# A change to a kernel

A Trainium2 kernel in Tile. Each change is traced through the code before it is run; then its result is given, and at the end why.

## The inputs

From the reference program:

~~~python
D_MODEL = 1024
BATCH = 1
SEQ = 256
DEPTH = 2
N_EVEN = (DEPTH + 1) // 2
N_ODD = DEPTH // 2
A_QK_DIM = 64
A_V_DIM = 2 * A_QK_DIM
A_WIDTH = D_MODEL // 2
A_HEADS = A_WIDTH // A_V_DIM
ROPE_DIM = A_QK_DIM // 4
ROPE_THETA = 500000.0
Q_BLOCK = 128
B_WIDTH = D_MODEL // 2
B_HEADS = 8
B_HEAD_DIM = B_WIDTH // B_HEADS
CONV_WIDTH = 4
LRU_C = 8.0
IN_WIDTH = 3 * A_WIDTH + 2 * B_WIDTH
POOL_WINDOWS = (2, 4, 8, 16)
POOL_GROUPS = len(POOL_WINDOWS)
POOL_GROUP_DIM = D_MODEL // POOL_GROUPS
FFN_DIM = 2816
N_EXPERTS = 8
TOP_K = 2
EXPERT_DIM = 3584
NORM_EPS = 1e-6
SUBLN_EPS = 1e-5
kernel_name = "hybrid_diffattn_rglru_pool_moe"
~~~

The reference program's inputs, by name, type and shape:

~~~text
x: float32 [1, 256, 1024]
ln_mix_even: float32 [1, 1024]
w_in_even: float32 [1, 1024, 2560]
lam_q1: float32 [1, 64]
lam_k1: float32 [1, 64]
lam_q2: float32 [1, 64]
lam_k2: float32 [1, 64]
subln_g: float32 [1, 128]
conv_w: float32 [1, 4, 512]
conv_b: float32 [1, 512]
rg_wa: float32 [1, 8, 64, 64]
rg_ba: float32 [1, 8, 64]
rg_wx: float32 [1, 8, 64, 64]
rg_bx: float32 [1, 8, 64]
rg_lam: float32 [1, 512]
w_out_even: float32 [1, 1024, 1024]
ln_ffn_even: float32 [1, 1024]
ffn_wg: float32 [1, 1024, 2816]
ffn_wu: float32 [1, 1024, 2816]
ffn_wd: float32 [1, 2816, 1024]
ln_mix_odd: float32 [1, 1024]
pool_w: float32 [1, 4, 256, 256]
pool_scale: float32 [1, 1024]
ln_ffn_odd: float32 [1, 1024]
router_w: float32 [1, 1024, 8]
moe_wg: float32 [1, 8, 1024, 3584]
moe_wu: float32 [1, 8, 1024, 3584]
moe_wd: float32 [1, 8, 3584, 1024]
final_g: float32 [1024]
~~~

## The kernel

This version passes the check below. Parts that the changes do not touch are left out, as marked.

~~~python
import math
from contextlib import ExitStack
import numpy as np
import concourse.bass as bass
import concourse.tile as tile
from concourse import mybir
from concourse._compat import with_exitstack
F32 = mybir.dt.float32
F32R = mybir.dt.float32r
BF16 = mybir.dt.bfloat16
I32 = mybir.dt.int32
U32 = mybir.dt.uint32
AF = mybir.ActivationFunctionType
OP = mybir.AluOpType
AX = mybir.AxisListType
P = 128
S = 256
D = 1024
KD = D // P
NT = S // P
W = 2048
H = 4
FFN = 2816
FC = FFN // 256
E = 8
ED = 3584
# ... lines 27 to 33 stand in the diff
HALLEY = math.sqrt(3 / 8)
LAM_INIT = 0.8 - 0.6 * math.exp(-0.3 * 0)
C_MASK, C_TRI, C_ONE, C_IOTA, C_ROPE, C_BAND = 0, 128, 256, 384, 512, 576
NB = 3 * 4 * P
C_END = C_BAND + NB
# ... lines 39 to 46 stand in the diff
    act, dve, pool, pe, sp = nc.scalar, nc.vector, nc.gpsimd, nc.tensor, nc.sync
    ctx.enter_context(tc.manual_schedule())
    keep = ctx.enter_context(tc.tile_pool(name="keep", bufs=1))
    raws = ctx.enter_context(tc.tile_pool(name="raws", bufs=RA))
    halves = ctx.enter_context(tc.tile_pool(name="halves", bufs=HB))
    ps = ctx.enter_context(tc.tile_pool(name="ps", bufs=1, space=bass.MemoryType.PSUM))
    def bank(tag, name):
        return ps.tile([P, 512], F32, tag=tag, name=name, bufs={"acc": 4, "gu": 3, "tp": 1}[tag])
    h = keep.tile([P, NT, D], F32, name="h")
    cs = keep.tile([P, C_BAND], F32, name="cs")
    pr = keep.tile([P, Q_END], F32, name="pr")
    act.dma_start(pr, prm)
    sp.dma_start(h[:, :, 0:512], x.rearrange("(t p) d -> p t d", p=P)[:, :, 0:512])
    ident = pr[:, Q_ID:Q_ID + P]
    junk = keep.tile([P, D // 2], BF16, name="junk")
    warm = keep.tile([P, 2], F32, name="warm")
    pool.memset(warm, 0.0)
    dve.memset(junk, 0.0)
    act.activation(warm, warm, AF.Copy)
    def keep_warm(n, src):
        b = bank("gu", "warm")
        for _ in range(n):
            pe.matmul(b[:, 0:src.shape[-1]], src[:, 0:P], src, start=True, stop=True)
    keep_warm(WARM[2], junk)
# ... lines 71 to 78 left out
    for n in range(E * EC + 1):
        if n < E * EC:
# ... lines 81 to 83 left out
    raw, split, at = {}, {}, {"load": 0, "piece": 0}
    slots = [raws] * RA
    class Again:
        def __init__(self, t):
            self.t = t
        def tile(self, *a, **k):
            return self.t
    def more_slots(new):
        slots[:0] = new
    def load_to(n):
        while at["load"] < min(n, len(order)):
# ... lines 95 to 100 left out
            for a in range(cut):
                if i == 0 and a:
                    sp.dma_start(h[:, :, 512:1024], x.rearrange("(t p) d -> p t d", p=P)[:, :, 512:1024])
                s_ = slice(a * W // cut, (a + 1) * W // cut)
# ... lines 105 to 109 left out
    def split_half(i, a, eng=None):
        if i >= len(order) or (i, a) in split:
            return
        s_ = slice(a * W // 2, (a + 1) * W // 2)
        r = raw[i][:, s_]
        hi, lo = split[i, a] = [halves.tile([P, W // 2], F32R, tag=tag, name=f"{tag}{i}{a}") for tag in ("hi", "lo")]
        act.activation(hi, r, AF.Copy)
        (eng or (pool if on_pool(i, a) else dve)).tensor_tensor(lo, r, hi.bitcast(F32), op=OP.subtract)
# ... lines 118 to 120 left out
    def run_quarters(parts, splits, jobs, eng):
        for q, mms in enumerate(parts):
# ... lines 123 to 126 left out
            for job in jobs.get(q + 0.5, ()):
# ... lines 128 to 131 left out
    def run_piece(products, jobs=None, when=(0, 2), eng=None):
        i = at["piece"]
        at["piece"] += 1
        width, mms = products
        mms = mms(blocks(i, width))
        n = len(mms) // 4
        load_to(i + 1 + len(slots))
        run_quarters([mms[q * n:(q + 1) * n] for q in range(4)], {q: [(i + 2, a)] for a, q in enumerate(when)}, jobs or {}, eng)
    def run_two(products, jobs):
        i = at["piece"]
        at["piece"] += 2
        m = [mms(blocks(i + j, width)) for j, (width, mms) in enumerate(products)]
        n = len(m[0]) // 2
        load_to(i + 1 + len(slots))
        run_quarters([m[j][a * n:(a + 1) * n] for a in range(2) for j in range(2)],
                     {2 * j + a: [(i + 2 + j, a)] for j in range(2) for a in range(2)}, jobs, None)
    def halve(dh, dl, src, scale=None):
        if scale is None:
            act.activation(dh, src, AF.Copy)
            dve.tensor_sub(dl, src, dh.bitcast(F32))
        else:
            act.activation(dh, src, AF.Copy, scale=scale)
            dve.scalar_tensor_tensor(dl, src, scale, dh.bitcast(F32), op0=OP.mult, op1=OP.subtract)
    nwt = keep.tile([P, 2, 8], F32, name="nwt")
    def rstd_steps(dst, v_):
        t_ = nwt[:, 1, 0:v_.shape[-1]]
        return [lambda: dve.tensor_scalar(dst.bitcast(I32), v_.bitcast(I32), -0.5, float(0x5F1FFFF9), op0=OP.mult, op1=OP.add),
                lambda: dve.scalar_tensor_tensor(t_, dst, -0.703952253, dst, op0=OP.mult, op1=OP.mult),
                lambda: dve.tensor_mul(t_, t_, v_),
                lambda: dve.scalar_tensor_tensor(dst, t_, 0.703952253 * 2.38924456, dst, op0=OP.add, op1=OP.mult),
                lambda: dve.scalar_tensor_tensor(t_, dst, HALLEY, dst, op0=OP.mult, op1=OP.mult),
                lambda: dve.tensor_mul(t_, t_, v_),
                lambda: dve.scalar_tensor_tensor(t_, t_, -1.25 / HALLEY, t_, op0=OP.add, op1=OP.mult),
                lambda: dve.scalar_tensor_tensor(dst, t_, 1.875, dst, op0=OP.add, op1=OP.mult)]
# ... lines 166 to 174 stand in the diff
    def finish_rs():
        for step in rs_steps():
            step()
    def new_xt(name):
        return [keep.tile([P, KD, S], F32R, tag="x" + p, name=name + p, bufs=2) for p in "hl"]
    def transpose_pair(kk):
        b = bank("gu", f"xt{kk}").rearrange("p (k s) -> p k s", k=2)
        for k2 in range(2):
            for t in range(NT):
                k = 2 * kk + k2
                pe.transpose(b[:, k2, t * P:(t + 1) * P], h[:, t, k * P:(k + 1) * P], ident)
        return b
    def halve_pair(kk, b, dst, gain, between=None):
        ks = [(2 * kk + k2, b[:, k2, :]) for k2 in range(2)]
        for k, src in ks:
            act.activation(dst[0][:, k, :], src, AF.Copy, scale=gain[:, k:k + 1])
        for k, src in ks:
            dve.scalar_tensor_tensor(dst[1][:, k, :], src, gain[:, k:k + 1], dst[0][:, k, :].bitcast(F32),
                                     op0=OP.mult, op1=OP.subtract)
# ... lines 194 to 197 left out
    rsr = keep.tile([P, S], F32, name="rsr")
    def rs_row_a(p):
        rows_["dg"] = p.tile([P, NT, P], F32, tag="dg", name="dg", bufs=1)
        for t in range(NT):
            dve.tensor_scalar(rows_["dg"][:, t, :], ident, rs[:, t:t + 1], None, op0=OP.mult)
    def rs_row_b():
        b = bank("tp", "rsr")
        for t in range(NT):
            pe.matmul(b[:, t * P:(t + 1) * P], cs[:, C_ONE:C_ONE + P], rows_["dg"][:, t, :], start=True, stop=True)
        act.activation(rsr, b[:, 0:S], AF.Copy)
    load_to(2)
    rows_ = {}
    with tc.tile_pool(name="mix", bufs=1) as mx:
# ... lines 211 to 222 left out
        for kk in range(2):
# ... lines 224 to 238 left out
        st = mx.tile([P, 8, 4], F32, name="st")
# ... lines 240 to 297 left out
        def conv(ch):
            act.activation(cv[:, ch, :], xb[:, ch, 4:], AF.Identity, bias=pr[:, Q_CB + ch:Q_CB + ch + 1],
                           scale=pr[:, Q_CW + 12 + ch:Q_CW + 13 + ch])
# ... lines 301 to 338 left out
        def rope(t, a):
            r0 = C_ROPE + t * 32
# ... lines 341 to 380 left out
        def scores_c(g):
            t, h0, hs = GROUPS[g]
            nk = (t + 1) * P
            for i in range(hs):
                e = es[t, h0 + i] = mx.tile([P, 2, S], F32, name="ex", bufs=4)
                for m in range(2):
                    c = 4 * m + h0 + i
                    act.activation(e[:, m, 0:nk], sb[g][m][:, i * nk:(i + 1) * nk], AF.Exp, bias=nmx[:, t, c:c + 1],
                                   scale=0.125, accum_out=sums[:, t, c:c + 1])
# ... lines 390 to 421 left out
        def values_b(t):
            for hd in range(H):
                act.activation(junk[:, 0:P], ob[t][:, hd * P:(hd + 1) * P], AF.Square,
                               accum_out=nrm[:, 0, 4 * t + hd:4 * t + hd + 1])
# ... lines 426 to 450 left out
        F = lambda f, *a: (lambda: f(*a))
# ... lines 452 to 455 left out
        bq = [bank("acc", f"q{t}") for t in range(NT)]
        run_piece(tokens(bq, 0), {0: [F(xb_out, 0, x0[0][:, 0:S]), F(xb_out, 1, x0[1][:, 0:S])],
                                  1: [F(conv, 0), F(xb_out, 2, x1[:, 0, :]), F(xb_out, 3, x1[:, 1, :])],
                                  2: [F(conv, 1)], 2.5: [prepare_more, prepare_b], 3: [F(conv, 2)]})
        run_piece(tokens(bq, 1), {0: [F(conv, 3)], 2: [F(gates_a, 0, 0)], 2.5: [prepare_c], 3: [F(gates_b, 0, 0)]})
        bk = [bank("acc", f"k{t}") for t in range(NT)]
        run_piece(tokens(bk, 0), {0: [F(qk_out, bq, 0, 0), F(rope, 0, 0), F(qk_out, bq, 0, 1), F(rope, 1, 0),
# ... lines 463 to 465 left out
        run_piece(tokens(bk, 1), {1: [F(qkT_a, 0, 0)], 2: [F(qkT_a, 0, 1), F(qkT_b, 0, 0)], 3: [F(qkT_b, 0, 1), lru_b]})
        g0, g1 = ch_bank("g0"), ch_bank("g1")
        run_piece(channels(g0), {0: [F(qk_out, bk, 1, 0), F(rope, 0, 1), F(qk_out, bk, 1, 1), F(rope, 1, 1)], 1: [lru_c],
                                 3: [lru_d, F(qkT_a, 1, 0)]})
        run_piece(channels(g1), {0: [F(qkT_a, 1, 1), F(qkT_b, 1, 0), F(qkT_b, 1, 1), F(gb_a, g0[:, 0, :], 0), F(gb_a, g0[:, 1, :], 1)],
                                 1: [F(gb_b, 0)],
                                 2: [F(scores_a, 0), F(gb_b, 1)], 3: [F(scores_b, 0)]})
        bv = [bank("acc", f"v{t}") for t in range(NT)]
        run_piece(tokens(bv, 0), {0: [F(gb_a, g1[:, 0, :], 2), F(gb_a, g1[:, 1, :], 3)], 0.5: [F(scores_a, 1), F(scores_c, 0)],
                                  1: [F(scores_b, 1)], 2.5: [F(scores_c, 1), F(scores_d, 0)], 3: [F(scores_a, 2)]})
        run_piece(tokens(bv, 1), {0: [F(weights_a, 0), F(scores_b, 2)],
                                  0.5: [F(scores_c, 2), F(scores_d, 1), F(weights_b, 0, dve.tensor_copy)],
                                  1: [F(gb_b, 2)], 2.5: [F(scores_d, 2), F(gb_b, 3)]})
        late_jobs[0] = {0: [F(weights_a, 1), F(v_out, bv, 0), F(v_out, bv, 1)], 1: [F(weights_b, 1, act.copy), F(weights_a, 2)],
                        2: [F(values_a, 0), F(weights_b, 2, act.copy)], 3: [F(values_b, 0), F(values_a, 1)]}
        late_jobs[1] = {0: [F(values_b, 1), values_c], 2: [F(values_d, 0), F(values_d, 1)],
                        3: [F(outT_a, 0), F(outT_a, 1), F(outT_b, 0), F(outT_b, 1)]}
        acc, het = {}, {}
        def out_products(pc):
            if pc == 0:
                for n in range(2):
                    for t in range(NT):
                        acc[t, n] = bank("acc", f"wo{t}{n}")
            k0 = (4, 6, 0, 2)[pc]
            return 512, lambda w: [(acc[t, n], mt[t_][:, k0 + k, t * P:(t + 1) * P], w(2 * n + k)[u],
                                    pc == 0 and k == 0 and i == 0, pc == 3 and k == 1 and i == 2)
                                   for n in range(2) for t in range(NT) for k in range(2) for i, (u, t_) in enumerate(PARTS)]
        for pc in range(2):
# ... lines 494 to 502 stand in the diff
        dve.tensor_add(hv, hv, acc[t, n])
    def norm_pair(kk, gain, dst, between=()):
        halve_pair(kk, transpose_pair(kk), dst, gain, between)
    run_piece(out_products(2))
# ... lines 507 to 514 stand in the diff
    cnt = late.tile([P, E], F32, name="cnt")
    most = late.tile([P, 1], I32, name="most")
# ... lines 517 to 543 stand in the diff
        i8 = iota[:, 0:E]
        for t in range(NT):
            dve.tensor_tensor(lower[:, t], i8.rearrange("p (a b) -> p a b", a=1).to_broadcast([P, E, E]),
                              i8.rearrange("p (a b) -> p a b", b=1).to_broadcast([P, E, E]), op=OP.is_lt)
    def scale_pool(a):
        v_ = raw[MOE0 - 1][:, a * W // 2:(a + 1) * W // 2].rearrange("p (g k c) -> p g k c", g=2, k=2)
        for k in range(2):
            pool.tensor_tensor(v_[:, :, k, :], v_[:, :, k, :], rows_["ps"][:, a], op=OP.mult)
    def gate_up(bs, first):
        if first:
            return P, lambda w: [(bs[g], w(2 * k + g)[u], xt[t_][:, k, :], k == 0 and i == 0, k == KD - 1 and i == 2)
                                 for k4 in range(2) for g in range(2) for i, (u, t_) in enumerate(PARTS)
                                 for k in range(4 * k4, 4 * k4 + 4)]
        return P, lambda w: [(bs[g], w(KD * g + k)[u], xt[t_][:, k, :], k == 0 and i == 0, k == KD - 1 and i == 2)
                             for g in range(2) for i, (u, t_) in enumerate(PARTS) for k in range(KD)]
    def down(c):
        ht = het.pop(c)
        if c == 0:
            for n in range(2):
                for t in range(NT):
                    acc[t, n] = bank("acc", f"dn{t}{n}")
        return 512, lambda w: [(acc[t, n], ht[t_][:, k, t * P:(t + 1) * P], w(2 * n + k)[u], c == 0 and k == 0 and i == 0,
                                c == FC - 1 and k == 1 and i == 2)
                               for n in range(2) for t in range(NT) for k in range(2) for i, (u, t_) in enumerate(PARTS)]
    def hidden(j, bs, eng=pool):
        c, k = divmod(j, 2)
        if k == 0:
            het[c] = [work.tile([P, 2, S], F32R, name=n, bufs=2) for n in ("heth", "hetl")]
        th_, tl_ = het[c]
        gu = work.tile([P, 2, S], F32, name="gu_", bufs=1)
        sg = work.tile([P, S], F32, name="sg", bufs=1)
        he = work.tile([P, S], F32, name="he", bufs=1)
        for g in range(2):
            dve.tensor_tensor(gu[:, g, :], bs[g], rsr, op=OP.mult)
        act.activation(sg, gu[:, 0, :], AF.Silu)
        eng.tensor_tensor(he, sg, gu[:, 1, :], op=OP.mult)
        act.activation(th_[:, k, :], he, AF.Copy)
        eng.tensor_tensor(tl_[:, k, :], he, th_[:, k, :].bitcast(F32), op=OP.subtract)
# ... lines 582 to 584 left out
    first = [[bank("acc", f"gu{j}{g}")[:, 0:S] for g in range(2)] for j in range(2)]
    run_two([gate_up(bs, True) for bs in first],
            {0: [load_late], 1: [F(norm_pair, 2, lnf, xt), F(norm_pair, 3, lnf, xt)], 1.5: [F(squares, 0)], 2.5: [F(squares, 1)],
             3.5: [finish_rs, F(rs_row_a, work)]})
    for j in range(2, 2 * FC):
        b = bank("gu", f"gu{j}")
        bs = [b[:, g * S:(g + 1) * S] for g in range(2)]
        if j == 2:
            jobs = {2: [rs_row_b], 3.5: [F(hidden, 0, first[0], dve)]}
        elif j == 3:
            jobs = {0.5: [F(hidden, 1, first[1], dve)], 2.5: [F(hidden, 2, prev)]}
        else:
            jobs = {0.5: [F(hidden, j - 1, prev)]}
        if j == 5:
            jobs[1] = [bands]
        if j == 2 * FC - 1:
            jobs[2] = [F(scale_pool, 0), F(scale_pool, 1)]
        run_piece(gate_up(bs, False), jobs)
        prev = bs
        if j == 2 * FC - 1:
            more_slots([Again(keep.tile([P, W], F32, tag="xl", name="spare", bufs=2))])
        if j % 2:
            run_piece(down(j // 2 - 1), {0: [F(hidden, j, bs, dve)]} if j == 2 * FC - 1 else None)
    xp = new_xt("xp")
    lno = pr[:, Q_LNO:Q_LNO + 8]
    steps = rs_steps()
    run_piece(down(FC - 1), {1.5: [F(add_half, 0, 0)], 2: [F(squares, 0, (0,))], 2.5: [F(add_half, 0, 1)],
                             3: [F(squares, 0, (1,)), F(add_half, 1, 0), F(squares, 1, (0,))]}, (0,), pool)
    tb = [transpose_pair(kk) for kk in range(2)]
    add_half(1, 1)
    tb.append(transpose_pair(2))
    halve_pair(0, tb[0], xp, lno)
    squares(1, (1,))
    halve_pair(1, tb[1], xp, lno, steps)
    halve_pair(2, tb[2], xp, lno, steps)
    for step in steps:
# ... lines 621 to 628 stand in the diff
            pz[t, n] = bank("acc", f"pw{t}{n}")
    pool_products = 256, lambda w: [(pz[t, n][:, g2 * 256:(g2 + 1) * 256], xp[t_][:, 4 * n + 2 * g2 + k2, t * P:(t + 1) * P],
                                     w(4 * n + 2 * g2 + k2)[u], k2 == 0 and i == 0, k2 == 1 and i == 2)
                                    for n in range(2) for t in range(NT) for g2 in range(2) for k2 in range(2)
                                    for i, (u, t_) in enumerate(PARTS)]
    def mixed_out(t, n):
        ns = slice(n * 512, (n + 1) * 512)
        halve(hh[:, t, ns], hl[:, t, ns], pz[t, n], rs[:, t:t + 1])
    def band(t, n):
        b = pd[t, n] = bank("acc", f"pd{t}{n}")
        for g2 in range(2):
            g = 2 * n + g2
            gs = slice(g * 256, (g + 1) * 256)
            if t == 0:
                terms = ((bah[:, 0, g, :], hh[:, 0, gs]), (bah[:, 0, g, :], hl[:, 0, gs]), (bal[:, g, :], hh[:, 0, gs]))
            else:
                terms = ((bah[:, 1, g, :], hh[:, 0, gs]), (bah[:, 1, g, :], hl[:, 0, gs]),
                         (bah[:, 2, g, :], hh[:, 1, gs]), (bah[:, 2, g, :], hl[:, 1, gs]))
            for i, (l, r) in enumerate(terms):
                pe.matmul(b[:, g2 * 256:(g2 + 1) * 256], l, r, start=i == 0, stop=i == len(terms) - 1)
    def band_out(t, n):
        hv = h[:, t, n * 512:(n + 1) * 512]
# ... lines 651 to 696 stand in the diff
    dve.tensor_tensor(ahead[:, :, :, 1, :], other, own, op=OP.is_gt)
    dve.tensor_tensor(ahead[:, :, :, 0, :], ahead[:, :, :, 0, :], lower, op=OP.mult)
    dve.tensor_reduce(rank, ahead, axis=AX.XY, op=OP.add)
    dve.tensor_scalar(mskb, rank, 1.5, None, op0=OP.is_lt)
    pp_ = bank("acc", "pos")
    pe.matmul(pp_[:, 0:E], trib[:, 0, :], mskb[:, 0, :], start=True, stop=True)
    pe.matmul(pp_[:, E:2 * E], trib[:, 1, :], mskb[:, 0, :], start=True, stop=False)
    pe.matmul(pp_[:, E:2 * E], trib[:, 0, :], mskb[:, 1, :], start=False, stop=True)
    for t in range(NT):
# ... lines 706 to 713 stand in the diff
        dve.tensor_scalar(sgn, rank, 0.0, 2.0, op0=OP.is_equal, op1=OP.mult)
        dve.tensor_sub(sgn, sgn, mskb)
        dve.tensor_mul(tmp8, sgn, lg)
        dve.tensor_reduce(gt[:, 0], tmp8, axis=AX.X, op=OP.add)
        dve.tensor_mul(gt[:, 0], gt[:, 0], rs)
    def slot_scalars_b():
        act.activation(gt[:, 1], gt[:, 0], AF.Tanh, scale=0.5)
        one8 = cs[:, C_ONE:C_ONE + E]
        for t in range(NT):
            dve.tensor_scalar(sc4[:, t, :, 0], one8, rs[:, t:t + 1], None, op0=OP.mult)
        for t in range(NT):
            dve.scalar_tensor_tensor(sc4[:, t, :, 1], one8, rs[:, t:t + 1], sc4[:, t, :, 0].bitcast(F32), op0=OP.mult, op1=OP.subtract)
        for t in range(NT):
            dve.scalar_tensor_tensor(cmb[:, t, :], sgn[:, t, :], gt[:, 1, t:t + 1], mskb[:, t, :], op0=OP.mult, op1=OP.add)
        for t in range(NT):
            dve.tensor_scalar(tmp8[:, t, :], cmb[:, t, :], rs[:, t:t + 1], 0.5, op0=OP.mult, op1=OP.mult)
        dve.tensor_copy(sc4[:, :, :, 2], tmp8)
        dve.tensor_sub(sc4[:, :, :, 3], tmp8, sc4[:, :, :, 2].bitcast(F32))
    def counted():
# ... lines 733 to 784 stand in the diff
    def down_products(bs, ht, first, last):
        return 512, lambda w: [(bs[j], ht[t_][:, k, :], w(2 * j + k)[u], first and k == 0 and i == 0, last and k == 1 and i == 2)
                               for j in range(2) for k in range(2) for i, (u, t_) in enumerate(PARTS)]
    def expert_down(n):
        e, c = divmod(n, EC)
        if c == 0:
            ycc[e] = [bank("acc", f"y{e}{i}") for i in range(2)]
# ... lines 792 to 799 stand in the diff
        b = bank("tp", f"mt{n}").rearrange("p (k s) -> p k s", k=4)
        for k2 in range(2):
            pe.transpose(b[:, k2, :], het[n][:, k2 * P:(k2 + 1) * P], ident)
        het[n] = b
    def expert_hidden_c(n):
        b = het[n]
        het[n] = [work.tile([P, 2, P], F32R, name=t_, bufs=2) for t_ in ("heth", "hetl")]
        halve(*het[n], b[:, 0:2, :])
# ... lines 808 to 817 stand in the diff
    N = E * EC
    last = len(order) - 1
    for n in range(N):
        e, c = divmod(n, EC)
        jobs = [{}, {}, {}]
        def do(piece, q, f, *a):
            jobs[piece].setdefault(q, []).append(F(f, *a))
        if n == 0:
            for kk in range(2, 4):
                do(0, 0, gather_b, 0, kk)
                do(0, 0, gather_c, 0, kk)
            do(0, 1, finish_rs)
            do(0, 2.5, slot_scalars_a)
            do(1, 0.5, slot_scalars_b)
        if n == 1:
            do(0, 1, slots_b, 0)
            do(0, 1.5, expert_hidden_a, 0, e, prev)
            do(1, 1, expert_hidden_b, 0)
            do(1, 2, expert_hidden_c, 0)
        elif n:
# ... lines 838 to 844 stand in the diff
            do(1, 1, scatter_b, e - 1, 0, 0)
            do(1, 3, scatter_b, e - 1, 0, 1)
            do(2, 1, scatter_a, e - 1, 1, ycc[e - 1][1])
# ... lines 848 to 867 stand in the diff
            do(2, 3, expert_hidden_c, n)
            do(2, 3, split_half, last, 0)
            do(2, 3, split_half, last, 1)
        if n:
            run_piece(expert_down(n - 1), jobs[2])
        prev = b
    e = E - 1
    def norm_out(scattered=lambda j, t: None):
        hg = raws.tile([P, W], F32, tag="raw", name="ho").rearrange("p (t d) -> p t d", t=NT)
        for j in range(2):
# ... lines 878 to 885 stand in the diff
            for t in range(NT):
                if t:
                    act.activation(hg[:, t, js], hg[:, t, js], AF.Copy, scale=rs[:, t:t + 1])
                else:
                    dve.tensor_scalar(hg[:, t, js], hg[:, t, js], rs[:, t:t + 1], None, op0=OP.mult)
                sp.dma_start(out[t * P:(t + 1) * P, js], hg[:, t, js])
    rows_["fg"] = raws.tile([P, W], F32, tag="raw", name="fg")[:, 0:D]
    sp.dma_start(rows_["fg"], row[:, R_FG:R_FG + D].to_broadcast([P, D]))
    run_piece(expert_down(N - 1), {2.5: [F(scatter_a, e, 0, ycc[e][0], halves)]})
    scatter_a(e, 1, ycc[e][1], halves)
    norm_out(lambda j, t: scatter_b(e, j, t))
    def whole(src, width):
        r = raws.tile([P, W], F32, tag="raw", name="over")
        sp.dma_start(r, src)
        n = W // 2 // width
        parts = []
        for a in range(2):
            s_ = slice(a * W // 2, (a + 1) * W // 2)
            hi, lo = (halves.tile([P, W // 2], F32R, tag=tag, name="over" + tag) for tag in ("hi", "lo"))
            act.activation(hi, r[:, s_], AF.Copy)
            dve.tensor_tensor(lo, r[:, s_], hi.bitcast(F32), op=OP.subtract)
            parts.append((hi, lo))
        return lambda b: [x_[:, b % n * width:(b % n + 1) * width] for x_ in parts[b // n]]
    def run(products, src):
        width, mms = products
# ... lines 911 to 940 stand in the diff
                run(expert_gate_up(b, xe[0], a), m_gu[(e * EC + c) * 2 + a])
            expert_hidden_a(0, 0, b)
            expert_hidden_b(0)
            expert_hidden_c(0)
            bs = [bank("acc", f"yo{j}") for j in range(2)]
            run(down_products(bs, het.pop(0), True, True), m_dn[e * EC + c])
            for j in range(2):
                dve.tensor_add(y[:, j], y[:, j], bs[j])
        for j in range(2):
            scatter_a(0, j, y[:, j])
            for t in range(NT):
                scatter_b(0, j, t)
    many = nc.values_load(most[0:1, 0:1], min_val=0, max_val=S)
    with tc.If(many > P):
        with tc.For_i(0, E, 1) as e_:
            rest_of(e_)
        norm_out()
def constants():
    c = np.zeros((P, C_END), np.float32)
    i = np.arange(P)
    c[:, C_MASK:C_MASK + P] = np.where(i[None, :] <= i[:, None], 0.0, NEG)
# ... lines 962 to 964 left out
    inv = np.float32(500000.0) ** (-np.arange(0, 16, 2, dtype=np.float32) / np.float32(16))
    for t in range(NT):
        ang = ((i + t * P).astype(np.float32)[:, None] * inv[None, :]).astype(np.float32)
        co, si = np.cos(ang), np.sin(ang)
        c[:, C_ROPE + 32 * t:C_ROPE + 32 * t + 32] = np.concatenate([co, co, -si, si], 1)
    src, dst = np.arange(S)[:, None], np.arange(S)[None, :]
    bands = [[], [], []]
    for w in WINDOWS:
        inside = (src <= dst) & (src > dst - w)
        a = inside / np.minimum(dst + 1, w) - (src == dst)
        for i, (r, q) in enumerate(((0, 0), (0, P), (P, P))):
            bands[i].append(a[r:r + P, q:q + P])
    c[:, C_BAND:C_END] = np.concatenate(sum(bands, []), 1)
    return c
def cols(a, n):
    return np.asarray(a).reshape(n, P).T
def rows(w, k):
    kt = w.shape[0] // P
    return w.reshape(kt // k, k, P, w.shape[1]).transpose(0, 2, 1, 3).reshape(kt // k, P, -1)
def wide_rows(w):
    return w.reshape(-1, 2, P, 2, 512).transpose(0, 2, 3, 1, 4).reshape(-1, P, W)
def channel_pairs(w):
    return w.reshape(KD, P, -1, 2, P).transpose(2, 1, 3, 0, 4).reshape(-1, P, W)
def by_row(w):
    return w.reshape(-1, P, 2, KD, P).transpose(0, 1, 3, 2, 4).reshape(-1, P, W)
def layout(i):
    g = {k: np.asarray(v) for k, v in i.items()}
    prm = np.concatenate([cols(g["ln_mix_even"], 8), cols(g["ln_ffn_even"], 8), cols(g["ln_mix_odd"], 8),
# ... lines 993 to 999 stand in the diff
        for c in range(4):
            for k in range(2):
                gate[64 * k:64 * k + 64, c, n, 64 * k:64 * k + 64] = w[2 * c + k]
    wi = g["w_in_even"][0]
    q, k, v, xb, gb = (wi[:, 512 * n:512 * n + 512] for n in range(5))
    w_in = np.concatenate([by_row(channel_pairs(xb)[:1]), channel_pairs(xb)[1:]] + [rows(w, 4) for w in (q, k)]
                          + [channel_pairs(gb), rows(v, 4)], 0)
    w_out = wide_rows(g["w_out_even"][0])[[2, 3, 0, 1]]
    def pair(a, b):
        n = a.shape[-1] // 256
        both = np.stack([a.reshape(2, 4, P, n, 256), b.reshape(2, 4, P, n, 256)], 4)
        return both.transpose(3, 0, 2, 1, 4, 5).reshape(2 * n, P, W)
    both = np.stack([g[n][0].reshape(KD, P, 2 * FC, P) for n in ("ffn_wg", "ffn_wu")], 0)
    w_gu = both.transpose(3, 2, 0, 1, 4).reshape(2 * FC, P, W)
    w_gu = np.concatenate([by_row(w_gu[:2]), w_gu[2:]], 0)
    w_dn = wide_rows(g["ffn_wd"][0])
    w_pool = g["pool_w"][0].reshape(4, 2, P, 256).transpose(2, 0, 1, 3).reshape(1, P, W)
    m_gu = np.concatenate([pair(g["moe_wg"][0, e], g["moe_wu"][0, e]) for e in range(E)], 0)
    m_dn = wide_rows(g["moe_wd"][0].reshape(E * ED, D))
    rtr = g["router_w"][0].reshape(KD, P, E).transpose(1, 0, 2)
    r = {"x": g["x"][0], "cst": constants(), "prm": prm, "row": row, "gate": gate, "rtr": rtr, "w_in": w_in,
         "w_out": w_out, "w_gu": w_gu, "w_dn": w_dn, "w_pool": w_pool, "m_gu": m_gu, "m_dn": m_dn}
    return {k: np.ascontiguousarray(v) for k, v in r.items()}
def kernel(**inputs):
# ... lines 1024 to 1027 left out
    for name, a in layout(inputs).items():
        arrays[f"in_{name}"] = a
        args.append(nc.dram_tensor(f"in_{name}", a.shape, mybir.dt.from_np(a.dtype), kind="ExternalInput").ap())
    o = nc.dram_tensor("out_0", (S, D), F32, kind="ExternalOutput").ap()
# ... lines 1032 to 1034 left out
    return np.asarray(r.results[0]["out_0"]).reshape(1, S, D)
~~~

## The check

Each version is built for the chip and then run in the instruction-level simulator with its race detector on. The run must end, and the outputs must be finite and agree with the reference within bounds. A version can fail by a data race, a semaphore race, a deadlock, NaN or inf, wrong values, a read of memory that it has not written, or a refusal by the build. The simulator fills memory that was never written with NaN and refuses most reads of bytes that still belong to an earlier tile. Tile gives a tile its slot at its first write; tiles of one tag take their slots in the order in which the code first writes them, while other ready work may be reordered; a deadlock over slots is found when the kernel is built.

## Change 1, to the kernel above

~~~diff
--- before.py
+++ after.py
@@ -27,7 +27,7 @@
 EC = ED // 256
 WINDOWS = (2, 4, 8, 16)
 NEG = -1.0e30
-RA, RB, RC, HB = 5, 3, 2, 5
+RA, RB, HB = 5, 5, 5
 WARM = (10, 8, 8)
 MOE0 = 10 + 4 + 3 * FC + 1
 PARTS = ((0, 0), (0, 1), (1, 0))
@@ -39,8 +39,8 @@
 Q_LNE, Q_LNF, Q_LNO, Q_LNR, Q_SUB, Q_CW, Q_CB, Q_BA, Q_BX, Q_LAM = 0, 8, 16, 24, 32, 33, 49, 53, 57, 61
 Q_ID = 65
 Q_END = Q_ID + P
-R_OG, R_FG, R_PS, R_LQ = 0, D, 2 * D, 3 * D
-R_END = 3 * D + 256
+R_FG, R_PS, R_LQ = 0, D, 2 * D
+R_END = 2 * D + 256
 @with_exitstack
 def hybrid_kernel(ctx, tc, x, cst, prm, row, gate, rtr, w_in, w_out, w_gu, w_dn, w_pool, m_gu, m_dn, out):
     nc = tc.nc
@@ -166,9 +166,9 @@
     ssq = keep.tile([P, NT, 2], F32, name="ssq")
     rs = keep.tile([P, NT], F32, name="rs")
     idb = keep.tile([P, P], BF16, name="idb")
-    def squares(j, ts=range(NT)):
+    def squares(j, ts=range(NT), src=h):
         for t in ts:
-            act.activation(junk, h[:, t, j * 512:(j + 1) * 512], AF.Square, scale=1.0 / 32, accum_out=ssq[:, t, j:j + 1])
+            act.activation(junk, src[:, t, j * 512:(j + 1) * 512], AF.Square, scale=1.0 / 32, accum_out=ssq[:, t, j:j + 1])
     def rs_steps():
         v_ = nwt[:, 0, 0:NT]
         return [lambda: dve.scalar_tensor_tensor(v_, ssq[:, :, 0], 1e-6, ssq[:, :, 1], op0=OP.add, op1=OP.add)] + rstd_steps(rs, v_)
@@ -494,9 +494,8 @@
             run_piece(out_products(pc), late_jobs[pc])
     late = ctx.enter_context(tc.tile_pool(name="late", bufs=1))
     rawb = ctx.enter_context(tc.tile_pool(name="rawb", bufs=RB))
-    work_ctx, mid_ctx = ExitStack(), ExitStack()
+    work_ctx = ExitStack()
     work = work_ctx.enter_context(tc.tile_pool(name="work", bufs=2))
-    mid = mid_ctx.enter_context(tc.tile_pool(name="mid", bufs=1, side="right"))
     xt = new_xt("xf")
     def add_half(n, t):
         hv = h[:, t, n * 512:(n + 1) * 512]
@@ -507,8 +506,6 @@
     lnf = pr[:, Q_LNF:Q_LNF + 8]
     run_piece(out_products(3), {2.5: [F(add_half, 0, 0)], 3: [F(add_half, 0, 1), F(norm_pair, 0, lnf, xt)]})
     norm_pair(1, lnf, xt)
-    hh = late.tile([P, NT, D], F32R, name="hh")
-    hl = late.tile([P, NT, D], F32R, name="hl")
     rt_ = late.tile([P, 7, NT, E], F32, name="rt_")
     lg, rank, cmb, pos, off, tmp8, sgn = (rt_[:, i] for i in range(7))
     gt = late.tile([P, 3, NT], F32, name="gt")
@@ -517,27 +514,24 @@
     mskb = late.tile([P, NT, E], BF16, name="mskb")
     sc4 = late.tile([P, NT, E, 4], F32R, name="sc4")
     iota = cs[:, C_IOTA:C_IOTA + P]
-    trib = mid.tile([P, 2, P], BF16, name="trib")
-    ahead = mid.tile([P, NT, E, 2, E], BF16, name="ahead")
-    lower = mid.tile([P, NT, E, E], BF16, name="lower")
-    rw = mid.tile([P, KD, E], F32, name="rw")
+    trib = late.tile([P, 2, P], BF16, name="trib")
+    ahead = late.tile([P, NT, E, 2, E], BF16, name="ahead")
+    lower = late.tile([P, NT, E, E], BF16, name="lower")
+    rw = late.tile([P, KD, E], F32, name="rw")
     ba = late.tile([P, W], F32R, tag="band", name="ba").rearrange("p (b g s) -> p b g s", g=4, s=P)
     bah, bal = ba[:, 0:3], ba[:, 3]
-    def row_of(r0):
-        r = mid.tile([P, D], F32, tag="row", name=f"row{r0}")
-        sp.dma_start(r, row[:, r0:r0 + D].to_broadcast([P, D]))
-        return r
     def load_late():
         sp.dma_start(rw, rtr)
-        rows_["ps"] = row_of(R_PS).rearrange("p (a g c) -> p a g c", a=2, g=2)
-        for i in range(2):
-            t_ = mid.tile([P, (i + 1) * 512], F32, tag="hg", name=f"bnd{i}", bufs=2)
-            sp.dma_start(t_, cst[:, C_BAND + 512 * i:C_BAND + 512 * (1 + 2 * i)])
-            rows_[i] = t_
+        ps_ = late.tile([P, D], F32, tag="hl", name="ps_")
+        sp.dma_start(ps_, row[:, R_PS:R_PS + D].to_broadcast([P, D]))
+        rows_["ps"] = ps_.rearrange("p (a g c) -> p a g c", a=2, g=2)
+        bn = late.tile([P, NB], F32, tag="hh", name="bn")
+        sp.dma_start(bn, cst[:, C_BAND:C_END])
+        rows_["band"] = bn.rearrange("p (b g s) -> p b g s", g=4, s=P)
     def bands():
-        for i in range(2):
-            pool.tensor_copy(bah[:, i:1 + 2 * i], rows_[i].rearrange("p (b g s) -> p b g s", g=4, s=P))
-        pool.tensor_tensor(bal, rows_[0].rearrange("p (g s) -> p g s", g=4), bah[:, 0].bitcast(F32), op=OP.subtract)
+        for i in range(3):
+            pool.tensor_copy(bah[:, i], rows_["band"][:, i])
+        pool.tensor_tensor(bal, rows_["band"][:, 0], bah[:, 0].bitcast(F32), op=OP.subtract)
         pool.tensor_copy(trib, cs[:, C_TRI:C_TRI + 2 * P].rearrange("p (a s) -> p a s", a=2))
         for k in range(KD):
             pool.tensor_scalar(rw[:, k, :], rw[:, k, :], pr[:, Q_LNR + k:Q_LNR + k + 1], None, op0=OP.mult)
@@ -621,8 +615,9 @@
         step()
     split_half(MOE0, 1, pool)
     work_ctx.close()
-    rawc = ctx.enter_context(tc.tile_pool(name="rawc", bufs=RC))
-    more_slots([rawc] * RC)
+    work = ctx.enter_context(tc.tile_pool(name="experts", bufs=2))
+    more_slots([work.tile([P, W], F32, tag="y", name="once1", bufs=1)])
+    hh, hl = (late.tile([P, NT, D], F32R, tag=t_, name=t_) for t_ in ("hh", "hl"))
     pz, pd = {}, {}
     for n in range(2):
         for t in range(NT):
@@ -651,46 +646,35 @@
         dve.tensor_add(hv, hv, pd[t, n])
     run_piece(pool_products, {1: [F(norm_pair, 3, lno, xp)], 1.5: [F(mixed_out, 0, 0)],
                               2.5: [F(mixed_out, 1, 0)], 3.5: [F(mixed_out, 0, 1)]}, eng=pool)
-    rows_["og"] = row_of(R_OG)
     hT = keep.tile([P, KD, S], F32, tag="xh", name="hT", bufs=2)
-    hg = [mid.tile([P, D], F32, tag="hg", name=f"hg{t}", bufs=2) for t in range(NT)]
     mixed_out(1, 1)
     def logits(b):
         for t in range(NT):
             for k in range(KD):
                 pe.matmul(b[:, t * E:(t + 1) * E], hT[:, k, t * P:(t + 1) * P], rw[:, k, :], start=k == 0, stop=k == KD - 1)
     ones = cs[:, C_ONE:C_ONE + P].bitcast(BF16)
-    def gained(t, n):
-        ns = slice(n * 512, (n + 1) * 512)
-        pool.tensor_tensor(hg[t][:, ns], h[:, t, ns], rows_["og"][:, ns], op=OP.mult)
     for n in range(2):
         for t in range(NT):
             band(t, n)
-    more_slots([Again(late.tile([P, W], F32, tag="band", name="spare2"))])
+    more_slots([Again(late.tile([P, W], F32, tag=t_, name="spare" + t_)) for t_ in ("band", "hl")]
+               + [late.tile([P, W], F32, tag="hh", name="once2")])
     load_to(MOE0 + 2 + len(slots))
     for t in range(NT):
         band_out(t, 0)
-    for t in range(NT):
-        gained(t, 0)
     tb = [transpose_pair(kk) for kk in range(2)]
     act.copy(hT[:, 0:2, :], tb[0])
     for t in range(NT):
         band_out(t, 1)
-    for t in range(NT):
-        gained(t, 1)
     dve.tensor_copy(hT[:, 2:4, :], tb[1])
     tb = [transpose_pair(kk) for kk in range(2, 4)]
     act.copy(hT[:, 4:6, :], tb[0])
     dve.tensor_copy(hT[:, 6:8, :], tb[1])
     lgb = bank("tp", "lg")
     logits(lgb)
-    more_slots([keep.tile([P, W], F32, tag="xh", name="once", bufs=2)])
+    more_slots([Again(keep.tile([P, W], F32, tag="xh", name="spare3", bufs=2))])
     load_to(MOE0 + 2 + len(slots))
     keep_warm(WARM[0], ones)
     squares(0)
-    for t in range(NT):
-        act.activation(hh[:, t, 0:512], hg[t][:, 0:512], AF.Copy)
-        dve.tensor_sub(hl[:, t, 0:512], hg[t][:, 0:512], hh[:, t, 0:512].bitcast(F32))
     dve.tensor_copy(lg, lgb[:, 0:NT * E].rearrange("p (t e) -> p t e", t=NT))
     other, own = (lg.rearrange("p t (a b) -> p t a b", **{n: 1}).to_broadcast([P, NT, E, E]) for n in "ab")
     dve.tensor_tensor(ahead[:, :, :, 0, :], other, own, op=OP.is_equal)
@@ -706,8 +690,6 @@
         pe.matmul(pp_[:, 2 * E:3 * E], trib[:, 1, :], mskb[:, t, :], start=t == 0, stop=t == NT - 1)
     keep_warm(WARM[1], ones)
     dve.tensor_scalar(off, mskb, 512.0, -512.0, op0=OP.mult, op1=OP.add)
-    for t in range(NT):
-        act.activation(hh[:, t, 512:1024], hg[t][:, 512:1024], AF.Copy)
     squares(1)
     def slot_scalars_a():
         dve.tensor_copy(cnt, pp_[:, 2 * E:3 * E])
@@ -733,52 +715,61 @@
         dve.tensor_reduce(gt[:, 2, 0:1], cnt, axis=AX.X, op=OP.max)
         dve.tensor_copy(most, gt[:, 2, 0:1])
     xe = [keep.tile([P, 2, KD, P], F32R, tag="x" + "hl"[i], name=f"xe{i}", bufs=2) for i in range(2)]
+    lnr = pr[:, Q_LNR:Q_LNR + 8]
     selT, scl, sel = {}, {}, {}
-    def gather_a(p):
-        s_ = sel[p] = late.tile([P, NT, 2, P], F32R, tag="sel", name="sel")
-        for t in range(NT):
-            for i in range(2):
-                dve.tensor_scalar(s_[:, t, i, :], iota, pos[:, t, 2 * p + i:2 * p + i + 1], None, op0=OP.is_equal)
+    def gather_a(e):
+        s_ = sel[e] = late.tile([P, NT, P], F32R, tag="sel", name="sel", bufs=2)
+        for t in range(NT):
+            dve.tensor_scalar(s_[:, t, :], iota, pos[:, t, e:e + 1], None, op0=OP.is_equal)
     gb_ = {}
-    def gather_b(p, kk):
-        gb_[p, kk] = [bank("acc", f"xe{p}{kk}{i}").rearrange("p (k e s) -> p k e s", k=2, e=2) for i in range(2)]
-        for b, src in zip(gb_[p, kk], (hh, hl)):
-            for k2 in range(2):
-                k = 2 * kk + k2
-                for t in range(NT):
-                    pe.matmul(b[:, k2], src[:, t, k * P:(k + 1) * P], sel[p][:, t], start=t == 0, stop=t == NT - 1)
-    def gather_c(p, kk):
-        if p == 1 and kk == 0:
-            xe.append(keep.tile([P, 2, KD, P], F32R, tag="xh", name="xe2", bufs=2))
-        for u, copy in enumerate((act.copy, dve.tensor_copy)):
-            for i in range(2):
-                copy(xe[(2 * p + i) % 3][:, u, 2 * kk:2 * kk + 2, :], gb_[p, kk][u][:, :, i, :])
-    def slots_a(p):
-        b = bank("tp", f"st{p}").rearrange("p (e s) -> p e s", e=2)
-        for i in range(2):
+    def gather_b(e, kk, s_=None):
+        s_ = (sel[e] if s_ is None else s_).bitcast(F32)
+        b = gb_[kk] = bank("acc", f"xe{kk}").rearrange("p (k s) -> p k s", s=P)
+        for k2 in range(2):
+            k = 2 * kk + k2
             for t in range(NT):
-                pe.transpose(b[:, i, t * P:(t + 1) * P], sel[p][:, t, i, :].bitcast(F32), ident)
-        selT[p] = work.tile([P, 2, S], F32R, name="selT", bufs=2)
-        act.copy(selT[p], b)
-    def slots_b(p):
-        b = bank("tp", f"sl{p}")
-        for i in range(2):
-            for t in range(NT):
-                pe.matmul(b[:, 4 * i:4 * i + 4], sel[p][:, t, i, :], sc4[:, t, 2 * p + i, :], start=t == 0, stop=t == NT - 1)
-        s2 = scl[p] = work.tile([P, 4, 3], F32, name="scl", bufs=2)
-        dve.tensor_copy(s2[:, :, 0:2], b[:, 0:8].rearrange("p (a b) -> p a b", b=2))
+                pe.matmul(b[:, k2], h[:, t, k * P:(k + 1) * P], s_[:, t], start=t == 0, stop=t == NT - 1)
+    def gather_c(e, kk):
+        x_ = xe[e % 2]
+        for k2 in range(2):
+            k = 2 * kk + k2
+            act.activation(x_[:, 0, k, :], gb_[kk][:, k2], AF.Copy, scale=lnr[:, k:k + 1])
+            dve.scalar_tensor_tensor(x_[:, 1, k, :], gb_[kk][:, k2], lnr[:, k:k + 1], x_[:, 0, k, :].bitcast(F32),
+                                     op0=OP.mult, op1=OP.subtract)
+    yt = {}
+    def slots_a(e, s_=None):
+        b = bank("tp", f"st{e}")
+        for t in range(NT):
+            pe.transpose(b[:, t * P:(t + 1) * P], (sel[e] if s_ is None else s_)[:, t, :].bitcast(F32), ident)
+        if not yt:
+            yt[0] = work.tile([P, 4, 512], F32R, tag="y", name="yt", bufs=1)
+        selT[e] = yt[0][:, 2, e % 2 * S:(e % 2 + 1) * S]
+        act.copy(selT[e], b[:, 0:S])
+    def slots_b(e, s_=None, s4=None):
+        b = bank("tp", f"sl{e}")
+        for t in range(NT):
+            pe.matmul(b[:, 0:4], (sel[e] if s_ is None else s_)[:, t, :], sc4[:, t, e, :] if s4 is None else s4[:, t, :],
+                      start=t == 0, stop=t == NT - 1)
+        s2 = scl[e] = work.tile([P, 2, 3], F32, tag="scl", name="scl", bufs=2)
+        dve.tensor_copy(s2[:, :, 0:2], b[:, 0:4].rearrange("p (a b) -> p a b", b=2))
         dve.tensor_tensor(s2[:, :, 2], s2[:, :, 0], s2[:, :, 1], op=OP.add)
     yparts, ycc = {}, {}
     def scatter_a(e, n, y, pool_=None):
-        tiles = yparts[e, n] = [(pool_ or work).tile([P, 512], F32R, tag=t_, name=t_, bufs=1) for t_ in ("yh", "yl")] \
-            if pool_ is None else [pool_.tile([P, W // 2], F32R, tag=t_, name="y" + t_)[:, 0:512] for t_ in ("hi", "lo")]
-        halve(*tiles, y)
+        yparts[e, n] = [yt[0][:, i] for i in range(2)] if pool_ is None else \
+            [pool_.tile([P, W // 2], F32R, tag=t_, name="y" + t_)[:, 0:512] for t_ in ("hi", "lo")]
+        halve(*yparts[e, n], y)
+    ho = {}
     def scatter_b(e, n, t):
         b = bank("acc", f"sc{t}{n}")
         for i in range(2):
-            pe.matmul(b, selT[e // 2][:, e % 2, t * P:(t + 1) * P], yparts[e, n][i], start=i == 0, stop=i == 1)
-        hv = h[:, t, n * 512:(n + 1) * 512]
-        dve.tensor_add(hv, hv, b)
+            pe.matmul(b, selT[e][:, t * P:(t + 1) * P], yparts[e, n][i], start=i == 0, stop=i == 1)
+        src = ho.get(0, h)
+        if (e, n, t) == (0, 0, 0):
+            ho[1] = late.tile([P, NT, D], F32, tag="hh", name="ho")
+        ns = slice(n * 512, (n + 1) * 512)
+        dve.tensor_add(ho[1][:, t, ns], src[:, t, ns], b)
+        if (e, n, t) == (0, 1, 1):
+            ho[0] = ho[1]
     def expert_gate_up(b, x_, a):
         return 512, lambda w: [(b, x_[:, t_, 4 * a + k], w(k)[u], 4 * a + k == 0 and i == 0, 4 * a + k == KD - 1 and i == 2)
                                for k in range(4) for i, (u, t_) in enumerate(PARTS)]
@@ -792,8 +783,8 @@
         return down_products(ycc[e], het.pop(n), c == 0, c == EC - 1)
     def expert_hidden_a(n, e, b):
         sg = work.tile([P, 256], F32, name="sg", bufs=1)
-        he = het[n] = work.tile([P, 256], F32, name="he", bufs=1)
-        s2 = scl[e // 2][:, 2 * (e % 2):2 * (e % 2) + 2, 2]
+        he = het[n] = sg
+        s2 = scl[e][:, :, 2]
         act.activation(sg, b[:, 0:256], AF.Silu, scale=s2[:, 0:1])
         dve.scalar_tensor_tensor(he, sg, s2[:, 1:2], b[:, 256:512], op0=OP.mult, op1=OP.mult)
     def expert_hidden_b(n):
@@ -808,10 +799,6 @@
     split_half(MOE0 + 2, 0, pool)
     dve.tensor_add(pos, off, pp_[:, 0:2 * E].rearrange("p (t e) -> p t e", t=NT))
     gather_a(0)
-    for t in range(NT):
-        dve.tensor_sub(hl[:, t, 512:1024], hg[t][:, 512:1024], hh[:, t, 512:1024].bitcast(F32))
-    mid_ctx.close()
-    work = ctx.enter_context(tc.tile_pool(name="experts", bufs=2, side="right"))
     for kk in range(2):
         gather_b(0, kk)
         gather_c(0, kk)
@@ -838,7 +825,6 @@
             do(0, 1, expert_hidden_b, n - 1)
             do(0, 2, expert_hidden_c, n - 1)
         if n == 2:
-            do(1, 1, slots_a, 0)
             do(2, 1, counted)
         if c == 1 and e > 0:
             do(0, 1, scatter_a, e - 1, 0, ycc[e - 1][0])
@@ -848,20 +834,19 @@
         if c == 2 and e > 0:
             do(0, 3, scatter_b, e - 1, 1, 0)
             do(1, 1, scatter_b, e - 1, 1, 1)
-        if e % 2 and e + 1 < E and 4 <= c < 11:
-            p = (e + 1) // 2
+        if c == 10:
+            do(2, 1, slots_a, e)
+        if e + 1 < E and 4 <= c < 11:
             if c == 4:
-                do(2, 2, gather_a, p)
+                do(2, 2, gather_a, e + 1)
             elif c < 9:
-                do(1, 2, gather_b, p, c - 5)
-                do(2, 0, gather_c, p, c - 5)
+                do(1, 2, gather_b, e + 1, c - 5)
+                do(2, 0, gather_c, e + 1, c - 5)
             elif c == 9:
-                do(1, 1, slots_a, p)
-            else:
-                do(1, 1, slots_b, p)
+                do(1, 1, slots_b, e + 1)
         b = bank("gu", f"mg{n}")
-        run_piece(expert_gate_up(b, xe[e % 3], 0), jobs[0])
-        run_piece(expert_gate_up(b, xe[e % 3], 1), jobs[1], (0, 2) if n < N - 1 else ())
+        run_piece(expert_gate_up(b, xe[e % 2], 0), jobs[0])
+        run_piece(expert_gate_up(b, xe[e % 2], 1), jobs[1], (0, 2) if n < N - 1 else ())
         jobs[2].setdefault(0, []).insert(0, F(expert_hidden_a, n, e, b))
         if n == N - 1:
             do(2, 2, expert_hidden_b, n)
@@ -878,8 +863,8 @@
             js = slice(j * 512, (j + 1) * 512)
             for t in range(NT):
                 scattered(j, t)
-                squares(j, (t,))
-                pool.tensor_tensor(hg[:, t, js], h[:, t, js], rows_["fg"][:, js], op=OP.mult)
+                squares(j, (t,), ho[0])
+                pool.tensor_tensor(hg[:, t, js], ho[0][:, t, js], rows_["fg"][:, js], op=OP.mult)
         finish_rs()
         for j in range(2):
             js = slice(j * 512, (j + 1) * 512)
@@ -911,30 +896,18 @@
         for dst, l, r, start, stop in mms(whole(src, width)):
             pe.matmul(dst, l, r, start=start, stop=stop)
     def rest_of(e):
-        s_ = late.tile([P, NT, 2, P], F32R, tag="sel", name="sel")
+        s_ = late.tile([P, NT, P], F32R, tag="sel", name="sel", bufs=2)
         s4 = work.tile([P, NT, 4], F32R, name="s4", bufs=1)
         y = rawb.tile([P, W], F32, tag="raw", name="y")[:, 0:D].rearrange("p (j c) -> p j c", j=2)
-        selT[0] = work.tile([P, 2, S], F32R, tag="selT", name="selT", bufs=2)
-        s2 = scl[0] = work.tile([P, 4, 3], F32, tag="scl", name="scl", bufs=2)
         dve.memset(y, 0.0)
         for t in range(NT):
-            dve.tensor_scalar(s_[:, t, 0, :], iota, pos[:, t, bass.ds(e, 1)], -128.0, op0=OP.subtract, op1=OP.is_equal)
+            dve.tensor_scalar(s_[:, t, :], iota, pos[:, t, bass.ds(e, 1)], -128.0, op0=OP.subtract, op1=OP.is_equal)
             dve.tensor_copy(s4[:, t, :], sc4[:, t, bass.ds(e, 1), :].bitcast(F32))
-        for k in range(KD):
-            for u, src in enumerate((hh, hl)):
-                b = bank("acc", "xo")[:, 0:P]
-                for t in range(NT):
-                    pe.matmul(b, src[:, t, k * P:(k + 1) * P], s_[:, t, 0, :], start=t == 0, stop=t == NT - 1)
-                (dve.tensor_copy if u else act.copy)(xe[0][:, u, k, :], b)
-        b = bank("tp", "so")
-        for t in range(NT):
-            pe.transpose(b[:, t * P:(t + 1) * P], s_[:, t, 0, :].bitcast(F32), ident)
-        act.copy(selT[0][:, 0, :], b[:, 0:S])
-        b = bank("tp", "s4")
-        for t in range(NT):
-            pe.matmul(b[:, 0:4], s_[:, t, 0, :], s4[:, t, :], start=t == 0, stop=t == NT - 1)
-        dve.tensor_copy(s2[:, 0:2, 0:2], b[:, 0:4].rearrange("p (a b) -> p a b", b=2))
-        dve.tensor_tensor(s2[:, 0:2, 2], s2[:, 0:2, 0], s2[:, 0:2, 1], op=OP.add)
+        for kk in range(KD // 2):
+            gather_b(0, kk, s_)
+            gather_c(0, kk)
+        slots_a(0, s_)
+        slots_b(0, s_, s4)
         with tc.For_i(0, EC, 1) as c:
             b = bank("gu", "go")
             for a in range(2):
@@ -993,7 +966,7 @@
                           cols(g["ln_ffn_odd"], 8),
                           cols(g["subln_g"], 1), cols(g["conv_w"], 16), cols(g["conv_b"], 4), cols(g["rg_ba"], 4),
                           cols(g["rg_bx"], 4), cols(g["rg_lam"], 4), np.eye(P, dtype=np.float32)], 1)
-    row = np.concatenate([g["ln_ffn_odd"].ravel(), g["final_g"].ravel(), g["pool_scale"].ravel(),
+    row = np.concatenate([g["final_g"].ravel(), g["pool_scale"].ravel(),
                           g["lam_q1"].ravel(), g["lam_q2"].ravel(), g["lam_k1"].ravel(), g["lam_k2"].ravel()])[None]
     gate = np.zeros((P, 4, 2, P), np.float32)
     for n, w in enumerate((g["rg_wa"][0], g["rg_wx"][0])):
~~~

### Trace

1. Hunks in order.
   - Constants: `RB` goes from 3 to 5, `RC` goes, and `R_OG` leaves `row`; `R_END` becomes `2 * D + 256`.
   - `squares` gains `src`.
   - Pool `mid` goes; its tiles `trib`, `ahead`, `lower`, `rw` move to `late`.
   - `load_late` and `bands`: `ps_` in late tag "hl", `bn` in late tag "hh".
   - Pool "experts" opens earlier, with `once1` in tag "y". `hh`, `hl` become tagged tiles.
   - `gained`/`hg` are removed. New load slots: `spareband`, `sparehl`, `once2` (tag "hh"), `spare3` (tag "xh").
   - Gather is per expert from `h`, with the gain applied in `gather_c`; `sel` has 2 slots; `yt` is in tag "y".
   - `scatter_b` writes `ho`, a late tile of tag "hh".
   - `he = sg`; `xe[e % 2]`; job timing; `norm_out` reads `ho[0]`; `rest_of` reuses the helpers; the host `row` shrinks.

2. Host row. The kernel reads `R_FG = 0`, `R_PS = D`, `R_LQ = 2 * D`. The new concatenation is final_g (1024), pool_scale (1024), four lambda vectors (256). The offsets match, and `R_END` equals 2304.

3. Tags "hl" and "band". "hl" is written in the order `ps_`, `hl`, `sparehl`. `ps_` is last read by `scale_pool` at `j == 2 * FC - 1`, before `mixed_out` writes `hl`; `hl` is last read by `band`, issued before the `load_to` that follows `more_slots`. "band" runs `ba`, then `spareband`, also after the `band` matmuls. Both close.

4. Do the `Again` slots get overwritten before their splits are issued? Lines 95 to 100 are left out; taking a rotation with once-only tiles consumed, the persistent slots are 5 + 5 + 1 = 11 if the left-out lines add `rawb`, as 5 + 3 + 1 + 2 = 11 before. `run_piece` at i loads at most index i + len(slots), reusing the place of piece i, whose splits were issued in run i − 2. The explicit `load_to(MOE0 + 2 + len(slots))` reaches pieces up to MOE0 + 1, whose splits come with `pool_products` at piece MOE0 − 1. Nothing printed shows an early overwrite.

5. Gather. `b` is one acc bank viewed as four blocks of 128, with blocks 0 and 1 used. Operands are `h` (F32) and `s_.bitcast(F32)`, so both are F32. `h` must stay unmodified until the last gather, at e = 6, c = 8. `scatter_b` no longer writes `h`, and `gather_c` multiplies by `lnr` columns where the old code used the `R_OG` row. That closes.

6. `xe` reuse. e = 0 reads `xe[0]`; `gather_c(1, ·)` writes `xe[1]` at c = 6 to 9. e = 1 writes `xe[0]` for expert 2 at c = 6, after its last read at e = 0, c = 13. For n = 0, kk 0 and 1 are gathered before `expert_gate_up(..., 0)`, and kk 2 and 3 in its jobs, ahead of the a = 1 piece. Tag "xh" has two slots; `xp` and `hT` are finished before `xe0` and `spare3` need them.

7. `sel`, `scl`, `yt`. `sel[2]` is first written at e = 1, c = 4, and takes the slot of `sel[0]`, last transposed by `slots_a(0)` at n = 10. `scl[2]` at e = 1, c = 9 takes the slot of `scl[0]`, last used by `expert_hidden_a(13)`. `yt` is first written at n = 10, in the slot of `once1`, whose load is split some pieces after MOE0. `selT[e]` alternates halves of `yt[0][:, 2]`, and `scatter_b` of expert e runs at e + 1, c = 1 and 2, before `slots_a(e + 1)` at c = 10. These close.

8. `he = sg`: `scalar_tensor_tensor(he, sg, ..., b[...])` writes over its own input elementwise, with the same pattern and one PSUM input. The Trainium skill allows at most one tensor input from PSUM on VectorE. Partial overlap, which it warns about, is absent.

9. `scatter_b` in the main loop. Order for expert 0: (0,0,0) and (0,0,1) at n = 15; (0,1,0) and (0,1,1) at n = 16. On (0,0,0), `ho[1] = late.tile(..., tag="hh", name="ho")` and `src = h`. After (0,1,1), `ho[0] = ho[1]`. Tag "hh" then holds, in order, `bn`, `hh`, `once2`, `ho`; `late` has `bufs=1`, and each predecessor is finished. From expert 1 on, source and destination are the same tile. Main path closes.

10. `scatter_b` called again from `rest_of`. The printed tail runs `scatter_a(0, j, y[:, j])` then `scatter_b(0, j, t)` with the literal 0. Does the test `(e, n, t) == (0, 0, 0)` hold there? Yes, at j = 0, t = 0. At that point `ho[0]` is the tile from n = 15, so `src` is old `ho`, and line `ho[1] = late.tile([P, NT, D], F32, tag="hh", name="ho")` makes a second tile in the same one-slot tag.

11. Following it: `dve.tensor_add(ho[1][:, t, ns], src[:, t, ns], b)` is the first write of the new tile, so it needs the slot. The only "hh" slot holds old `ho`, freed only after its last accessor. This same instruction reads old `ho`, as do the later calls (0,0,1), (0,1,0) and (0,1,1), because `src = ho.get(0, h)` is still old until the last of them. The add waits for a release that waits for the add.

12. Can the branch escape? `with tc.If(many > P)` is a run-time condition; its body, with `tc.For_i(0, E, 1)` and `rest_of(e_)`, is traced at build whatever the token counts. The cycle therefore stands even for inputs that never overflow. The old code wrote `h` in place and had no new tile here.

13. Remaining spots: `norm_out` reads `ho[0]`, which the main path sets. `slots_a(0, s_)` and `slots_b(0, s_, s4)` in `rest_of` write `selT[0]` and `scl[0]` through existing tags. No other failure is seen there; the SBUF total cannot be formed from the printed lines, while the removed `mid` offsets most of the additions.

14. The forecast: the self-waiting first write of the second `ho` in the overflow branch holds on every schedule and is met at build, ahead of any numeric check. The build is expected to report a deadlock over the "hh" slot.

Verdict before the run: it deadlocks (chance of passing: 6 in 100).

### Result

The version deadlocked.

~~~text
DeadlockException: Deadlock detected!
Tile ho_12681 (needed by I-12682, InstTensorTensor from kernel.py::770) is waiting for a slot of tag 'hh' of pool 'late' (bufs=1); all of that tag's slots are held by ho_4664.
If the tiles on a line above must be live at the same time, raise bufs= for their tag or give some of them another tag.
  line 1005, in kernel: with tile.TileContext(nc) as tc:
~~~

## Trying a fix

Steps 10 and 11 found this: I-12682 is the `dve.tensor_add` in `scatter_b`, ho_12681 the tile that `rest_of` makes, ho_4664 the main path's, in late's one "hh" slot. The allocation must happen only while `ho` is empty; `yt` is already guarded so.

~~~diff
--- before.py
+++ after.py
@@ -765,5 +765,5 @@
             pe.matmul(b, selT[e][:, t * P:(t + 1) * P], yparts[e, n][i], start=i == 0, stop=i == 1)
         src = ho.get(0, h)
-        if (e, n, t) == (0, 0, 0):
+        if not ho:
             ho[1] = late.tile([P, NT, D], F32, tag="hh", name="ho")
         ns = slice(n * 512, (n + 1) * 512)
~~~

The first main-path call still makes `ho[1]`; `rest_of` then finds both entries naming that tile and adds in place, so no second tile asks for "hh". No tile or space is added, and `h` stays unwritten for the overflow gather. What remains is a later fault the deadlock hid, likely in the run-time branch, the SBUF total or the numeric bounds. Chance of passing: 85 in 100.

The patched version passed the check.

The run confirms that the build now completes and that the check's outputs agree; the patched version was not run on a chip. The guard cures the fault: later calls add into the existing sums. It gives up no part of the change and adds no new tile. The result does not show whether the inputs entered the overflow branch, so the values there are supported by the code alone. The printed lines show no other place to mend.

## Why change 1 failed

A tile that takes its slot at its first write cannot be claimed by an instruction that reads the tile holding the tag's only slot. The check's description gives the slot rule, and that such a deadlock is found at build. Before the change, `scatter_b` added into `h` in place, so the helper could be called from both paths without asking for a new SBUF tile; its only new tile was the PSUM bank.

On a chip. The build stops while the instructions are being ordered, so no program exists and nothing reaches a chip.

The trace in hindsight. The forecast of a deadlock was right. Steps 10 to 12 decided it and hold.

Step 5 is slightly wrong: "until the last gather, at e = 6, c = 8". That is right for the main loop, but `rest_of` calls `gather_b(0, kk, s_)`, which reads `h` later still. Nothing in the printed lines writes `h` in between, so the closing stands.

Step 6 misplaces the gathers: `gather_c` is issued for c from 5 to 8, in the same n as `gather_b`. So `xe[1]` is written at c = 5 to 8, and `xe[0]` for expert 2 from c = 5, not "c = 6 to 9" and "c = 6". The last read of `xe[0]` for expert 0, at e = 0, c = 13, still comes first, so the conclusion stands.

Step 4 rested on left-out lines and an assumed rotation of slots. On that assumption its 11 holds only until `pool_products`: the `Again` tiles `spareband`, `sparehl` and `spare3` bring the new total to 14, and `spare2` brought the old one to 12. The pass of the patched version found no fault from this in the simulator, nor from the main-path reuse in steps 6 to 9. It also answers the doubt in step 13 over the SBUF total, since the build went through.

To carry over. When a helper with more than one caller comes to allocate a tile on particular arguments, check whether those arguments recur, and whether every slot of the tag is then held by a tile that the claiming write, or an instruction that must follow it, still uses.
